# Two attention blocks, a state-space branch and a gated feed-forward layer

A Trainium2 kernel in Tile, and a series of changes to it. Each change is traced through the code, then its result is given.

Every projection runs through `linear`, which streams weight pieces, splits each into `hi` and `lo` on ScalarE and VectorE, and adds three products per 128-row slice into PSUM before an evacuation function reads the sum. Activations are transposed on TensorE and split the same way by `to_split`, which sets one `ready` flag per pair of slices. Attention heads, norms, gates and the state-space parameters are Python generators in `Bg`, which `linear` advances by one step after each slice. The order in which these generators issue instructions fixes who reads whose write, and the framework adds the semaphores for that order. The flags `ready` and `scaled` and the count `live[0]` of the four staging tiles keep the issue order right.

## The inputs

The reference program's inputs, by name, type and shape:

~~~text
x: float32 [1, 256, 2048]
mem: float32 [1, 256, 2048]
norm_g: float32 [2, 2048]
w_in: float32 [2, 2048, 7168]
na_rpb: float32 [2, 6, 15, 31]
mem_norm_g: float32 [2048]
w_mem_kv: float32 [2, 2048, 1024]
w_out: float32 [2, 2048, 2048]
final_g: float32 [2048]
norm1_w_2: float32 [1, 2048]
w_in_2: float32 [1, 2048, 8192]
lam_re_2: float32 [1, 64, 64]
lam_im_2: float32 [1, 64, 64]
log_step_2: float32 [1, 64]
ssm_b_re_2: float32 [1, 64, 64, 16]
ssm_b_im_2: float32 [1, 64, 64, 16]
ssm_c_re_2: float32 [1, 64, 16, 64]
ssm_c_im_2: float32 [1, 64, 16, 64]
ssm_d_2: float32 [1, 1024]
w_glu_2: float32 [1, 1024, 1024]
b_glu_2: float32 [1, 1024]
q_norm_w_2: float32 [1, 64]
k_norm_w_2: float32 [1, 64]
lambda_q1_2: float32 [1, 64]
lambda_k1_2: float32 [1, 64]
lambda_q2_2: float32 [1, 64]
lambda_k2_2: float32 [1, 64]
subln_w_2: float32 [1, 128]
w_proj_ssm_2: float32 [1, 1024, 2048]
w_proj_attn_2: float32 [1, 1024, 2048]
w_out_2: float32 [1, 2048, 2048]
rel_bias_2: float32 [32, 8]
norm2_w_2: float32 [1, 2048]
w_ffn_gate_2: float32 [1, 2048, 5632]
w_ffn_up_2: float32 [1, 2048, 5632]
w_ffn_down_2: float32 [1, 5632, 2048]
~~~

## The kernel

This version passes the check below. Parts that the changes do not touch are left out, as marked.

~~~python
import math
from collections import deque
from contextlib import ExitStack
import numpy as np
import concourse.bass as bass
import concourse.tile as tile
from concourse import mybir
from concourse.masks import make_identity
F32 = mybir.dt.float32
F32R = mybir.dt.float32r
AF = mybir.ActivationFunctionType
ALU = mybir.AluOpType
AX = mybir.AxisListType
PSUM = bass.MemoryType.PSUM
DRAM = bass.MemoryType.DRAM
T = 256
D = 2048
EPS = 1e-6
NEG = -1e30
HD = 128
SCALE = HD ** -0.5
HEADS1 = [("na", h) for h in range(6)] + [("dl", h) for h in range(6)]
LAMBDA_INIT = 0.2
BIG = 2.0 ** 64
GELU_C = math.sqrt(2.0 / math.pi)
MAGIC = 1.5 * 2.0 ** 23
CODY = (6.28125, 0.0019350051879882812, 3.019916050391e-07)
PI_LO = 3.1415925
AHEAD = 3
WBUFS = 5
HALVES = ((0, 6), (6, 11))
class Bg:
    def __init__(self, width):
        self.width = width
        self.now = 0
        self.wait = deque()
        self.live = []
    def add(self, gen, now=False, delay=2):
        if now:
            self.live.append([self.now + delay, gen, 0])
        else:
            self.wait.append((self.now + delay, gen))
    def idle(self):
        return not self.live and not self.wait
    def step(self):
        self.now += 1
        while self.wait and sum(t[2] for t in self.live) < self.width:
            self.live.append([*self.wait.popleft(), 1])
        for t in list(self.live):
            if t[0] <= self.now:
                try:
                    t[0] = self.now + (next(t[1]) or 1)
                except StopIteration:
                    self.live.remove(t)
    def until(self, cond):
        while not cond():
            assert self.live or self.wait
            self.step()
class Split:
    def __init__(self, pool, n, tag):
        self.hi = [pool.tile([128, 2, T], F32R, tag=f"{tag}h{i}", name=f"{tag}h{i}") for i in range(n)]
        self.lo = [pool.tile([128, 2, T], F32R, tag=f"{tag}l{i}", name=f"{tag}l{i}") for i in range(n)]
        self.fresh()
    def fresh(self, scaled=False):
        self.ready = [False] * len(self.hi)
        self.scaled = not scaled
class Stream:
    def __init__(self, nc, plan, wpool, spool):
        self.nc, self.wpool, self.spool = nc, wpool, spool
        self.src = [(w, j) for w in plan for j in range(w.shape[0])]
        self.loaded = deque()
        self.nload = 0
        self.nsplit = 0
        self.pieces = {}
    def load(self, upto):
        while self.nload < min(upto, len(self.src)):
            src, j = self.src[self.nload]
            w = self.wpool.tile([128, 2, 512], F32, tag="w", name="w")
            self.nc.sync.dma_start(out=w, in_=src[j])
            self.loaded.append(w)
            self.nload += 1
    def split(self, upto):
        nc = self.nc
        while self.nsplit < min(upto, len(self.src)):
            self.load(self.nsplit + WBUFS)
            w = self.loaded.popleft()
            hi = self.spool.tile([128, 2, 512], F32R, tag="whi", name="whi")
            lo = self.spool.tile([128, 2, 512], F32R, tag="wlo", name="wlo")
            nc.scalar.copy(hi, w)
            nc.vector.tensor_sub(lo, w, hi.bitcast(F32))
            self.pieces[self.nsplit] = (hi, lo)
            self.nsplit += 1
def build(tc, nc, A, out, upto=99):
    ctx = ExitStack()
    with ctx:
        ctx.enter_context(tc.manual_schedule())
        _build(ctx, tc, nc, A, out, upto)
def _build(ctx, tc, nc, A, out, upto):
    pool = lambda name, bufs=1, **k: ctx.enter_context(tc.tile_pool(name=name, bufs=bufs, **k))
# ... lines 100 to 111 left out
    idn = const.tile([128, 128], F32, name="idn")
    make_identity(nc, idn)
    vec = const.tile([128, A["vecs"].shape[1]], F32, name="vec")
    nc.scalar.dma_start(out=vec, in_=A["vecs"])
    mhalf = const.tile([128, 16], F32, name="mhalf")
    nc.vector.memset(mhalf, -0.5)
    warm = const.tile([128, 1], F32, name="warm")
    nc.scalar.activation(warm, mhalf[:, 0:1], AF.Exp)
    VNG = [vec[:, 0:16], vec[:, 16:32]]
    VMG = vec[:, 32:48]
    VN1 = vec[:, 48:64]
    VN2 = vec[:, 64:80]
    wqk = const.tile([128, 1], F32, name="wqk")
    nc.vector.tensor_tensor(out=wqk, in0=vec[:, 80:81], in1=vec[:, 81:82], op=ALU.mult)
    nc.vector.tensor_scalar(out=wqk, in0=wqk, scalar1=0.125, scalar2=None, op0=ALU.mult)
    sub8 = const.tile([128, 1], F32, name="sub8")
# ... lines 128 to 143 left out
    def att(shape):
        p = att_ps.tile([128, 512], F32, tag="att", name="att")
        n = int(np.prod(shape))
        names = " ".join("abc"[: len(shape)])
        if len(shape) == 1:
            return p[:, 0:n]
        return p[:, 0:n].rearrange(f"p ({names}) -> p {names}", **dict(zip("abc", shape)))
    def linear(src, evac, nk=None):
        n = nk or len(src.hi)
        ps = lin_ps.tile([128, 2, 512], F32, tag="lin", name="lin")
        nkt = 2 * n
        for kt in range(nkt):
            g = kt // 2
            if kt % 2 == 0:
                bg.until(lambda: src.ready[g])
            i = pos[0] // 2
            st.split(i + 1 + AHEAD)
            hi, lo = st.pieces[i]
            j = pos[0] % 2
            for th in range(2):
                xh = src.hi[g][:, kt % 2, th * 128:(th + 1) * 128]
                xl = src.lo[g][:, kt % 2, th * 128:(th + 1) * 128]
                o = ps[:, th, :]
                nc.tensor.matmul(o, xh, hi[:, j, :], start=(kt == 0), stop=False)
                nc.tensor.matmul(o, xh, lo[:, j, :], start=False, stop=False)
                nc.tensor.matmul(o, xl, hi[:, j, :], start=False, stop=(kt == nkt - 1))
            pos[0] += 1
            if j == 1:
                del st.pieces[i]
            if kt == nkt - 1:
                bg.until(lambda: src.scaled)
                evac(ps)
            bg.step()
    def to_split(src, dst, kts, scale):
        ps = att([2, 256])
        for k in range(2):
            for th in range(2):
                nc.tensor.transpose(ps[:, k, th * 128:(th + 1) * 128], src[k][th], idn)
        yield
        g = kts // 2
        hi, lo = dst.hi[g], dst.lo[g]
        if scale is None or isinstance(scale, float) or scale.shape[1] == 1:
            if scale is None:
                nc.scalar.copy(hi, ps)
                nc.vector.tensor_sub(lo, ps, hi.bitcast(F32))
            else:
                nc.scalar.activation(hi, ps, AF.Copy, scale=scale)
                nc.vector.scalar_tensor_tensor(out=lo, in0=ps, scalar=scale, in1=hi.bitcast(F32), op0=ALU.mult, op1=ALU.subtract)
        else:
            sc = [scale[:, kts + k:kts + k + 1] for k in range(2)]
            for k, s in enumerate(sc):
                nc.scalar.activation(hi[:, k, :], ps[:, k, :], AF.Copy, scale=s)
            for k, s in enumerate(sc):
                nc.vector.scalar_tensor_tensor(out=lo[:, k, :], in0=ps[:, k, :], scalar=s, in1=hi[:, k, :].bitcast(F32), op0=ALU.mult, op1=ALU.subtract)
        dst.ready[g] = True
        yield
    def blocks(t, c):
        return [[t[:, th, (c + k) * 128:(c + k + 1) * 128] for th in range(2)] for k in range(2)]
    def sumsq(src, ss, c):
        for th in range(2):
            junk = head_p.tile([128, 512], F32, tag="junk", name="junk")
            nc.scalar.activation(junk, src[:, th, :], AF.Square, accum_out=ss[:, th, c:c + 1])
    def prep(src, c, dst, scale, ss):
        if ss is not None:
            sumsq(src, ss, c)
            yield
        for h in range(2):
            yield from to_split(blocks(src, 2 * h), dst, 4 * c + 2 * h, scale)
    def rstd_of(ss, rs, n, eps):
        m = sm_p.tile([128, 2], F32, tag="ms", name="ms")
        nc.vector.reduce_sum(out=m, in_=ss, axis=AX.X)
        nc.vector.tensor_scalar(out=m, in0=m, scalar1=1.0 / n, scalar2=eps, op0=ALU.mult, op1=ALU.add)
        nc.gpsimd.tensor_tensor(out=rs, in0=m, in1=mhalf[:, 0:2], op=ALU.pow)
    x = [res.tile([128, 2, 512], F32, name=f"x{c}") for c in range(4)]
    hT = Split(res, 8, "hT")
    ss = res.tile([128, 2, 4], F32, name="ss")
    rs = res.tile([128, 2], F32, name="rs")
    rsh = res.tile([128, 2], F32, name="rsh")
    rsf = res.tile([128, 2], F32, name="rsf")
    ssf = res.tile([128, 2, 4], F32, name="ssf")
    a4 = res.tile([128, 2, 2, 32], F32, name="a4")
    def rstd_task(ss, eps=EPS):
        rstd_of(ss, rs, D, eps)
        nc.gpsimd.tensor_scalar(out=rsh, in0=rs, scalar1=0.5, scalar2=None, op0=ALU.mult)
        hT.scaled = True
    b1 = ExitStack()
    p1 = b1.enter_context(tc.tile_pool(name="b1", bufs=1))
    yT = Split(p1, 8, "yT")
    yT.fresh(True)
    hT.fresh(True)
    mkT = [p1.tile([128, 4, 256], F32, name=f"mkT{l}") for l in range(2)]
    mv = [p1.tile([128, 2, 512], F32, name=f"mv{l}") for l in range(2)]
    ssm_ = p1.tile([128, 2, 4], F32, name="ssm_")
    rsm = p1.tile([128, 2], F32, name="rsm")
    live, olive, glive = [0], [0], [0]
    def stage(n=512):
        bg.until(lambda: live[0] < 4)
        live[0] += 1
        return stg_p.tile([128, 2, n], F32, tag="stg", name="stg")
    def release():
        live[0] -= 1
    mem = [stage() for c in range(4)]
    for c in range(4):
        nc.sync.dma_start(out=mem[c], in_=A["mem"][c])
        st.load((2, 4, 5, 5)[c])
    def mem_task():
        for c in range(4):
            yield from prep(mem[c], c, yT, VMG, None)
            sumsq(mem[c], ssm_, c)
            release()
        rstd_of(ssm_, rsm, D, EPS)
        yT.scaled = True
    bg.add(mem_task())
    def between(c):
        fg = bias_p.tile([128, 512], F32, tag="bias", name="fg")
        nc.sync.dma_start(out=fg, in_=A["final_g"][:, c * 512:(c + 1) * 512])
        sumsq(x[c], ssf, c)
        yield
        nc.gpsimd.tensor_tensor(out=x[c][:, 0, :], in0=x[c][:, 0, :], in1=fg, op=ALU.mult)
        nc.vector.tensor_tensor(out=x[c][:, 1, :], in0=x[c][:, 1, :], in1=fg, op=ALU.mult)
        yield 2
        yield from prep(x[c], c, hT, VN1, ss)
        if c == 3:
            rstd_of(ssf, rsf, D, EPS)
            m = sm_p.tile([128, 2], F32, tag="ms", name="ms1")
            nc.vector.reduce_sum(out=m, in_=ss, axis=AX.X)
            nc.vector.tensor_tensor(out=m, in0=m, in1=rsf, op=ALU.mult)
            nc.vector.tensor_tensor(out=m, in0=m, in1=rsf, op=ALU.mult)
            nc.vector.tensor_scalar(out=m, in0=m, scalar1=1.0 / D, scalar2=EPS, op0=ALU.mult, op1=ALU.add)
            nc.gpsimd.tensor_tensor(out=rs, in0=m, in1=mhalf[:, 0:2], op=ALU.pow)
            nc.gpsimd.tensor_tensor(out=rs, in0=rs, in1=rsf, op=ALU.mult)
            nc.gpsimd.tensor_scalar(out=rsh, in0=rs, scalar1=0.5, scalar2=None, op0=ALU.mult)
            hT.scaled = True
    def prep_all(src, dst, scale, task):
        yield 10
        for c in range(4):
            nc.sync.dma_start(out=x[c], in_=A["x"][c])
            yield 2
        yield 4
        for c in range(4):
            yield from prep(src[c], c, dst, scale, ss)
        task()
    def scaled(dst, ps, r):
        nc.scalar.activation(dst[:, 0, :], ps[:, 0, :], AF.Copy, scale=r[:, 0:1])
        nc.vector.tensor_scalar(out=dst[:, 1, :], in0=ps[:, 1, :], scalar1=r[:, 1:2], scalar2=None, op0=ALU.mult)
    def mk_task(l, t):
        for h in range(0, 4, 2):
            ps = att([2, 256])
            for k in range(2):
                for th in range(2):
                    nc.tensor.transpose(ps[:, k, th * 128:(th + 1) * 128], t[:, th, (h + k) * 128:(h + k + 1) * 128], idn)
            yield
            nc.scalar.copy(mkT[l][:, h:h + 2, :], ps)
            yield
        live[0] -= 1
    prep_pool = ExitStack()
    par = ssm_params(nc, tc, prep_pool, A, bg, scratch, head_p, att, idn, a4, stage, release)
    bg.add(par.tasks[0], now=True)
    bg.add(prep_all(x, hT, VNG[0], lambda: rstd_task(ss)), now=True)
    for t in par.tasks[1:]:
        bg.add(t)
    for l in range(2):
        def ev_mk(ps):
            t = stage()
            scaled(t, ps, rsm)
            bg.add(mk_task(l, t), delay=3)
        linear(yT, ev_mk)
        linear(yT, lambda ps: scaled(mv[l], ps, rsm))
    yT.fresh()
    o_p = g_p = cos = sin = None
    def open_b1():
        bg.until(bg.idle)
        prep_pool.close()
        nonlocal o_p, g_p, cos, sin
        o_p = b1.enter_context(tc.tile_pool(name="o", bufs=2))
        g_p = b1.enter_context(tc.tile_pool(name="gt", bufs=1))
        p1 = b1.enter_context(tc.tile_pool(name="b1b", bufs=1))
        cos = p1.tile([128, 2, 64], F32, name="cos")
        sin = p1.tile([128, 2, 128], F32, name="sin")
        nc.sync.dma_start(out=cos, in_=A["cos"])
        nc.sync.dma_start(out=sin, in_=A["sin"])
    def attend(qs, ks, v, o, bias, kT, free):
        b = None
        if bias is not None:
            b = bias_p.tile([128, 2, 256], F32, tag="bias", name="bias")
            nc.sync.dma_start(out=b, in_=bias)
        qk = head_p.tile([128, 2, 256], F32, tag="qk", name="qk")
# ... lines 331 to 344 left out
        for th in range(2):
            nc.tensor.matmul(ps[:, th, :], qk[:, 0, th * 128:(th + 1) * 128], kT, start=True, stop=True)
        yield
        s = head_p.tile([128, 2, 256], F32, tag="s", name="s")
        mx = sm_p.tile([128, 2], F32, tag="mx", name="mx")
        sm = sm_p.tile([128, 2], F32, tag="sm", name="sm")
        if b is not None:
            for th in range(2):
                nc.vector.tensor_tensor_reduce(
# ... lines 354 to 357 left out
        else:
            nc.vector.tensor_reduce(out=mx, in_=ps, axis=AX.X, op=ALU.max, negate=True)
            for th in range(2):
                nc.scalar.activation(s[:, th, :], ps[:, th, :], AF.Exp, bias=mx[:, th:th + 1], scale=1.0, accum_out=sm[:, th:th + 1])
# ... lines 362 to 369 left out
        pT = head_p.tile([128, 2, 256], F32, tag="pT", name="pT")
# ... lines 371 to 380 left out
    def rope(t, n):
        w = n * 128
        for th in range(2):
            tt = t[:, th, 0:w].rearrange("p (u d) -> p u d", d=64)
            t1 = head_p.tile([128, 512], F32, tag="junk", name="rt1")
            t2 = head_p.tile([128, 512], F32, tag="rt", name="rt2")
# ... lines 387 to 396 left out
    for l in range(2):
        S = {}
        O = {}
        def ev_stage(key, nrope=0):
            def ev(ps):
                t = stage()
                S[key] = [t, 0]
                scaled(t, ps, rs)
                if nrope:
                    bg.add(rope(t, nrope))
            return ev
        def use(*keys):
            def f():
                for k in keys:
                    S[k][1] += 1
                    if S[k][1] == S[k][2]:
                        live[0] -= 1
            return f
        def unit(key, u):
            return S[key][0][:, :, u * 128:(u + 1) * 128]
        def cnt(g):
            O[g][1] += 1
        def new_o(g):
            bg.until(lambda: olive[0] < 2)
            olive[0] += 1
            t = o_p.tile([128, 2, 512], F32, tag="o", name="o")
            O[g] = [t, 0]
        def gate_task(g, kg, gt):
            while O[g][1] < 4:
                yield
            for th in range(2):
                nc.vector.scalar_tensor_tensor(out=gt[:, th, :], in0=gt[:, th, :], scalar=rsh[:, th:th + 1], in1=O[g][0][:, th, :], op0=ALU.mult, op1=ALU.mult)
            yield 2
            olive[0] -= 1
            for h in range(2):
                yield from to_split(blocks(gt, 2 * h), yT, 4 * kg + 2 * h, None)
            glive[0] = 0
        def ev_gate(g, kg):
            def ev(ps):
                bg.until(lambda: not glive[0])
                glive[0] = 1
                gt = g_p.tile([128, 2, 512], F32, tag="gt", name="gt")
                for th in range(2):
                    nc.scalar.activation(gt[:, th, :], ps[:, th, :], AF.Tanh, scale=rsh[:, th:th + 1])
                for th in range(2):
                    nc.vector.scalar_tensor_tensor(out=gt[:, th, :], in0=gt[:, th, :], scalar=1.0, in1=ps[:, th, :], op0=ALU.add, op1=ALU.mult)
                bg.add(gate_task(g, kg, gt), delay=4)
            return ev
        def ev_mq(ps):
            t = stage()
            scaled(t, ps, rs)
            S["MQ"] = [t, 0, 4]
            new_o("M")
            for h in range(4):
                bg.add(attend(t[:, :, h * 128:(h + 1) * 128], None, mv[l][:, :, h * 128:(h + 1) * 128],
                              O["M"][0][:, :, h * 128:(h + 1) * 128], None, mkT[l][:, h, :],
                              lambda: (use("MQ")(), cnt("M"))))
        for g in range(3):
            nr = [HEADS1[4 * g][0] == "dl", HEADS1[4 * g + 2][0] == "dl"]
            linear(hT, ev_stage(f"A{g}", 4 * nr[0]))
            def ev_b(ps):
                if o_p is None:
                    open_b1()
                ev_stage(f"B{g}", 2 * nr[1])(ps)
                new_o(g)
                S[f"A{g}"].append(2)
                S[f"B{g}"].append(3)
                for i in range(2):
                    a = unit(f"A{g}", 2 * i), unit(f"A{g}", 2 * i + 1), unit(f"B{g}", 2 + i)
                    bias = A["nab"][l, HEADS1[4 * g + i][1]] if HEADS1[4 * g + i][0] == "na" else A["dlb"]
                    bg.add(attend(*a, O[g][0][:, :, i * 128:(i + 1) * 128], bias, None,
                                  lambda g=g: (use(f"A{g}", f"B{g}")(), cnt(g))))
            def ev_c(ps):
                ev_stage(f"C{g}", 2 * nr[1])(ps)
                S[f"C{g}"].append(2)
                for i in range(2, 4):
                    kq = f"B{g}" if i == 2 else f"C{g}"
                    a = unit(kq, 0), unit(kq, 1), unit(f"C{g}", i)
                    bias = A["nab"][l, HEADS1[4 * g + i][1]] if HEADS1[4 * g + i][0] == "na" else A["dlb"]
                    keys = ("B", "C") if i == 2 else ("C",)
                    bg.add(attend(*a, O[g][0][:, :, i * 128:(i + 1) * 128], bias, None,
                                  lambda g=g, keys=keys: (use(*[k + str(g) for k in keys])(), cnt(g))))
            linear(hT, ev_b)
            if g == 0:
                linear(hT, ev_mq)
            linear(hT, ev_c)
            linear(hT, ev_gate(*((("M", 0), (0, 1), (1, 2))[g])))
        linear(hT, ev_gate(2, 3))
        hT.fresh(True)
        def ev_out(c):
            def ev(ps):
                nc.vector.tensor_add(x[c], x[c], ps)
                if l == 0:
                    bg.add(prep(x[c], c, hT, VNG[1], ss))
                    if c == 3:
                        bg.add(iter_task(lambda: rstd_task(ss)))
                else:
                    bg.add(between(c))
            return ev
        for c in range(4):
            linear(yT, ev_out(c))
        yT.fresh()
    b1.close()
    if upto == 1:
# ... lines 501 to 504 left out
    oy_p = right.enter_context(tc.tile_pool(name="oy", bufs=1, side="right"))
    OA = [oy_p.tile([128, 2, 512], F32, name=f"oa{g}") for g in range(2)]
    UY = [oy_p.tile([128, 512], F32, name=f"uy{q}") for q in range(4)]
    lamv = oy_p.tile([128, 4, 64], F32, name="lamv")
    nlam = res.tile([128, 1], F32, name="nlam")
    left = ExitStack()
    ssm_p = left.enter_context(tc.tile_pool(name="ssm", bufs=1))
    par_p = left.enter_context(tc.tile_pool(name="par", bufs=4))
    gelu_p = left.enter_context(tc.tile_pool(name="gelu", bufs=2))
    scan_p = left.enter_context(tc.tile_pool(name="scan", bufs=3))
    V = ssm_p.tile([128, 2, 32, 64], F32, name="V")
    nc.sync.dma_start(out=lamv, in_=A["lams"])
    def lam_task():
        e = sm_p.tile([128, 2], F32, tag="lam", name="lam")
        for i in range(2):
            j = head_p.tile([128, 64], F32, tag="junk", name="lj")
            nc.vector.tensor_tensor(out=j, in0=lamv[:, 2 * i, :], in1=lamv[:, 2 * i + 1, :], op=ALU.mult)
            nc.vector.reduce_sum(out=e[:, i:i + 1], in_=j, axis=AX.X)
        nc.scalar.activation(e, e, AF.Exp)
        nc.vector.tensor_tensor(out=nlam, in0=e[:, 1:2], in1=e[:, 0:1], op=ALU.subtract)
        nc.vector.tensor_scalar(out=nlam, in0=nlam, scalar1=-LAMBDA_INIT, scalar2=None, op0=ALU.add)
    def ev_u(c):
        def ev(ps):
            t = stage()
            scaled(t, ps, rs)
            bg.add(u_task(c, t), now=True)
        return ev
    def u_task(c, t):
        for q in range(2):
            u = UY[2 * c + q].rearrange("p (b k) -> p b k", k=64)
            for th in range(2):
                nc.vector.transpose(out=u[:, :, th * 32:(th + 1) * 32], in_=t[:, th, q * 256:(q + 1) * 256].rearrange("p (b i) -> p b i", i=32))
            yield
        live[0] -= 1
    def loads(q, kinds):
        tiles = []
        for k in kinds:
            t = par_p.tile([128, 8, 128], F32, tag="par", name="par")
            nc.sync.dma_start(out=t, in_=par.dram[k][q])
            tiles.append(t)
        return tiles
# ... lines 546 to 560 left out
    def scan():
# ... lines 562 to 564 left out
        for k in range(1, 63):
            t = scan_p.tile([128, 2, 2, 32], F32, tag="scan", name="scan")
# ... lines 567 to 573 left out
    def emit_y(q, now):
# ... lines 575 to 579 left out
        for b in range(8):
            nc.tensor.matmul(ps[:, b, :], kk[:, b, :], u[:, b, :], start=True, stop=False)
            nc.tensor.matmul(ps[:, b, :], dr[:, b, :], V[:, 0, 8 * q + b, :], start=False, stop=False)
            nc.tensor.matmul(ps[:, b, :], di[:, b, :], V[:, 1, 8 * q + b, :], start=False, stop=True)
            if b % 3 == 2:
                yield
        if q < 3:
            bg.add(emit_y(q + 1, loads(q + 1, ("k", "dr"))), now=True)
        yield
        y = ps.rearrange("p a b -> p (a b)")
        w = gelu_p.tile([128, 512], F32, tag="gw", name="gw")
# ... lines 591 to 604 left out
    def qknorm(t, n, key):
        w = n * 128
        for th in range(2):
            j = head_p.tile([128, 512], F32, tag="junk", name="qj")
            nc.scalar.activation(j[:, 0:w], t[:, th, 0:w], AF.Square)
            r = sm_p.tile([128, 8], F32, tag="qr", name="qr")
# ... lines 611 to 619 left out
    def diff_head(key, qs, ks, v, o, h, free):
        while key not in normed:
            yield
        yield 2
        b = bias_p.tile([128, 2, 256], F32, tag="bias", name="rb")
        nc.sync.dma_start(out=b, in_=A["relb"][h])
        qk = head_p.tile([128, 2, 256], F32, tag="qk", name="qk")
        ps = att([2, 256])
        for i, a in enumerate((qs, ks)):
            for th in range(2):
                nc.tensor.transpose(ps[:, i, th * 128:(th + 1) * 128], a[:, th, :], idn)
        yield
        nc.scalar.activation(qk[:, 0, :], ps[:, 0, :], AF.Copy, scale=wqk)
        nc.vector.tensor_copy(qk[:, 1, :], ps[:, 1, :])
        yield 2
        e = [head_p.tile([128, 2, 256], F32, tag=t, name="e" + t) for t in ("s", "rt")]
        mx = sm_p.tile([128, 2, 2], F32, tag="mx", name="mx")
        sm = sm_p.tile([128, 2, 2], F32, tag="sm", name="sm")
        for m in range(2):
            ps = att([2, 256])
            for th in range(2):
                nc.tensor.matmul(ps[:, th, :], qk[64 * m:64 * m + 64, 0, th * 128:(th + 1) * 128], qk[64 * m:64 * m + 64, 1, :], start=True, stop=True)
            yield
            for th in range(2):
# ... lines 644 to 651 left out
        r = sm_p.tile([128, 2, 2], F32, tag="rr", name="rr")
# ... lines 653 to 663 left out
        pT = head_p.tile([128, 2, 256], F32, tag="pT", name="pT")
# ... lines 665 to 675 left out
        q = sm_p.tile([128, 2, 2], F32, tag="so", name="so")
        for th in range(2):
            j = head_p.tile([128, 128], F32, tag="junk", name="oj")
# ... lines 679 to 690 left out
    def ev_qkv(key, n, uses):
        def ev(ps):
            t = stage()
            S2[key] = [t, uses]
            scaled(t, ps, rs)
            bg.add(qknorm(t, n, key))
        return ev
# ... lines 698 to 700 left out
        def u(key, i):
            return S2[f"{key}{g}"][0][:, :, i * 128:(i + 1) * 128]
        for i in which:
            a, n, b, m = places[i]
            def free(keys={a, b}):
                for k in keys:
                    e = S2[f"{k}{g}"]
                    e[1] -= 1
                    if e[1] == 0:
                        live[0] -= 1
                hdone[g] += 1
            bg.add(diff_head(f"{a}{g}", u(a, n), u(a, n + 1), u(b, m), OA[g][:, :, i * 128:(i + 1) * 128], 4 * g + i, free))
    gates = {}
    def ev_sig(key):
        def ev(ps):
            t = stage()
            for th in range(2):
                nc.scalar.activation(t[:, th, :], ps[:, th, :], AF.Tanh, scale=rsh[:, th:th + 1])
            gates[key] = t
        return ev
# ... lines 721 to 738 left out
    t_p = left.enter_context(tc.tile_pool(name="t2", bufs=1))
# ... lines 740 to 742 left out
    def ys_task(scale):
        for q in range(4):
            yield from to_split(blocks(y2[q], 0), ysT, 2 * q, scale)
    def ya_task(g):
        while hdone[g] < 4:
            yield
        for h in range(2):
            yield from to_split(blocks(OA[g], 2 * h), yaT, 4 * g + 2 * h, sub8)
    def ev_glu(c):
        def ev(ps):
            bgl = bias_p.tile([128, 512], F32, tag="bias", name="bgl")
            nc.sync.dma_start(out=bgl, in_=A["b_glu"][:, c * 512:(c + 1) * 512])
            for th in range(2):
                z = head_p.tile([128, 512], F32, tag="rt", name="gz")
                nc.vector.tensor_tensor(out=z, in0=ps[:, th, :], in1=bgl, op=ALU.add)
                nc.scalar.activation(z, z, AF.Tanh, scale=0.5)
                for q in range(2):
                    y = y2[2 * c + q][:, th, :]
                    nc.vector.scalar_tensor_tensor(out=y, in0=z[:, q * 256:(q + 1) * 256], scalar=1.0, in1=y, op0=ALU.add, op1=ALU.mult)
        return ev
    bg.add(ys_task(0.5), now=True)
    bg.add(ya_task(0))
    bg.add(ya_task(1))
    linear(hT, ev_sig("s1"))
    linear(ysT, ev_glu(0))
    linear(ysT, ev_glu(1))
    ysT.fresh()
    bg.add(ys_task(0.25), now=True)
    mT = None
    def m_task(j, a, b):
        nc.gpsimd.tensor_tensor(out=a[:, 0, :], in0=a[:, 0, :], in1=b[:, 0, :], op=ALU.add)
        nc.vector.tensor_tensor(out=a[:, 1, :], in0=a[:, 1, :], in1=b[:, 1, :], op=ALU.add)
        yield 2
        live[0] -= 1
        for h in range(2):
            yield from to_split(blocks(a, 2 * h), mT, 4 * j + 2 * h, 0.5)
        live[0] -= 1
    def ev_mix(key, j=None):
        def ev(ps):
            t = gates[key]
            for th in range(2):
                nc.vector.scalar_tensor_tensor(out=t[:, th, :], in0=t[:, th, :], scalar=1.0, in1=ps[:, th, :], op0=ALU.add, op1=ALU.mult)
        return ev
    linear(hT, ev_sig("a1"))
    for j in range(4):
        if j > 1:
            linear(hT, ev_sig(f"s{j}"))
            linear(hT, ev_sig(f"a{j}"))
        linear(ysT, ev_mix(f"s{j}"))
        linear(yaT, ev_mix(f"a{j}"))
        if j == 0:
            bg.until(bg.idle)
            right.close()
            right = ExitStack()
            m_p = right.enter_context(tc.tile_pool(name="mT", bufs=1, side="right"))
            mT = Split(m_p, 8, "mT")
        bg.add(m_task(j, gates[f"s{j}"], gates[f"a{j}"]))
    hT.fresh(True)
    r2h = res.tile([128, 2], F32, name="r2h")
    def rstd2():
        rstd_task(ss)
        nc.gpsimd.tensor_tensor(out=r2h, in0=rs, in1=rsh, op=ALU.mult)
    def ev_out2(c):
        def ev(ps):
            for th in range(2):
                nc.vector.scalar_tensor_tensor(out=x[c][:, th, :], in0=x[c][:, th, :], scalar=rsf[:, th:th + 1], in1=ps[:, th, :], op0=ALU.mult, op1=ALU.add)
            bg.add(prep(x[c], c, hT, VN2, ss))
            if c == 3:
                bg.add(iter_task(rstd2))
        return ev
# ... lines 813 to 816 left out
    act_p = ctx.enter_context(tc.tile_pool(name="act", bufs=1))
    aT = Split(act_p, 12, "aT")
    ff = [None]
    def ev_ffg(ps):
        t = stage()
        for th in range(2):
            nc.scalar.activation(t[:, th, :], ps[:, th, :], AF.Tanh, scale=rsh[:, th:th + 1])
        for th in range(2):
            nc.vector.scalar_tensor_tensor(out=t[:, th, :], in0=t[:, th, :], scalar=1.0, in1=ps[:, th, :], op0=ALU.add, op1=ALU.mult)
        ff[0] = t
    def ff_task(t, i):
        for h in range(2):
            yield from to_split(blocks(t, 2 * h), aT, 4 * i + 2 * h, None)
        live[0] -= 1
    def ev_ffu(i):
        def ev(ps):
            t = ff[0]
            for th in range(2):
                nc.vector.scalar_tensor_tensor(out=t[:, th, :], in0=t[:, th, :], scalar=r2h[:, th:th + 1], in1=ps[:, th, :], op0=ALU.mult, op1=ALU.mult)
            bg.add(ff_task(t, i), delay=3)
        return ev
    def ev_down(c, last):
        def ev(ps):
            for th in range(2):
                nc.vector.tensor_add(x[c][:, th, :], x[c][:, th, :], ps[:, th, :])
                if last:
                    nc.sync.dma_start(out=out[:, th, c * 512:(c + 1) * 512], in_=x[c][:, th, :])
        return ev
    for a, b in HALVES:
        for i in range(b - a):
            linear(hT, ev_ffg)
            linear(hT, ev_ffu(i))
        for c in range(4):
            linear(aT, ev_down(c, b == 11), nk=2 * (b - a))
        aT.fresh()
class ssm_params:
    def __init__(self, nc, tc, stack, A, bg, scratch, head_p, att, idn, a4, stage, release):
        self.dram = {k: [scratch.tile([128, 8, 128], F32, name=f"{k}{q}") for q in range(4)]
                     for k in ("br", "bi", "dr", "di", "k")}
        p = stack.enter_context(tc.tile_pool(name="prep", bufs=1, side="right"))
        raw_p = stack.enter_context(tc.tile_pool(name="praw", bufs=2, side="right"))
        mul = lambda o, a, b: nc.gpsimd.tensor_tensor(out=o, in0=a, in1=b, op=ALU.mult)
        add = lambda o, a, b: nc.vector.tensor_tensor(out=o, in0=a, in1=b, op=ALU.add)
        sub = lambda o, a, b: nc.vector.tensor_tensor(out=o, in0=a, in1=b, op=ALU.subtract)
        par = p.tile([128, 3, 32], F32, name="spar")
        dsk = p.tile([32, 32], F32, name="dsk")
        pr = p.tile([128, 32, 4], F32, name="pr")
        pi = p.tile([128, 32, 4], F32, name="pi")
        fr = p.tile([128, 32], F32, name="fr")
        fi = p.tile([128, 32], F32, name="fi")
        nc.scalar.dma_start(out=par, in_=A["s_par"])
        nc.scalar.dma_start(out=dsk, in_=A["s_d"])
        def small():
            W = {}
            def w(n):
                if n not in W:
                    W[n] = p.tile([128, 32], F32, name="sw_" + n)
                return W[n]
            ts = lambda o, a, s1, s2, o0, o1: nc.vector.tensor_scalar(out=o, in0=a, scalar1=s1, scalar2=s2, op0=o0, op1=o1)
            ts1 = lambda o, a, s1, o0: nc.vector.tensor_scalar(out=o, in0=a, scalar1=s1, scalar2=None, op0=o0)
            stt = lambda o, a, s, b, o0, o1: nc.vector.scalar_tensor_tensor(out=o, in0=a, scalar=s, in1=b, op0=o0, op1=o1)
            li = par[:, 1, :]
            yield 10
            nc.scalar.activation(w("dt"), par[:, 2, :], AF.Exp)
            ts1(w("lr"), par[:, 0, :], -1e-4, ALU.min)
            yield
            mul(w("m"), w("lr"), w("dt"))
            mul(w("ang"), li, w("dt"))
            yield
# ... lines 886 to 929 left out
            ts1(a4[:, 0, 1, :], pi[:, :, 3], -1.0, ALU.mult)
            self.small = True
            yield
        def part(e):
            q, z = e // 2, 4 * (e % 2)
            s = slice(4 * e, 4 * e + 4)
            braw = raw_p.tile([128, 2, 4, 32], F32, tag="braw", name="braw")
            nc.sync.dma_start(out=braw, in_=A["s_b"][e])
            craw = raw_p.tile([128, 2, 4, 32], F32, tag="craw", name="craw")
            nc.sync.dma_start(out=craw, in_=A["s_c"][e])
            yield 3
            while not self.small:
                yield
            if e == 1:
                yield 7
            t1 = head_p.tile([128, 512], F32, tag="rt", name="t1")
            t2 = head_p.tile([128, 512], F32, tag="s", name="t2")
            X = [head_p.tile([128, 4, 4, 32], F32, tag=t, name="X" + t) for t in ("qk", "pT")]
            def muls(out, t, n, ar, ai, br, bi):
                v = t[:, 0:4 * n * 32].rearrange("p (b t c) -> p b t c", b=4, c=32)
                mul(out, ar, br)
                nc.vector.tensor_tensor(out=v, in0=ai, in1=bi, op=ALU.mult)
                return v
            def bc(a, n):
                return a.to_broadcast([128, 4, n, 32])
# ... lines 955 to 958 left out
            B = [x[:, :, 3:4, :] for x in X]
# ... lines 960 to 963 left out
            sub(B[0], B[0], v1)
            add(B[1], B[1], v2)
            P = [t[:, s, 2::-1].rearrange("p b (t o) -> p b t o", o=1).to_broadcast([128, 4, 3, 32]) for t in (pr, pi)]
            bb = [bc(x, 3) for x in B]
            v1 = muls(X[0][:, :, 0:3, :], t1, 3, P[0], P[1], bb[0], bb[1])
            v2 = muls(X[1][:, :, 0:3, :], t2, 3, P[0], P[1], bb[1], bb[0])
            yield 3
            sub(X[0][:, :, 0:3, :], X[0][:, :, 0:3, :], v1)
            add(X[1][:, :, 0:3, :], X[1][:, :, 0:3, :], v2)
            ca_ = stage()
            ca = [ca_[:, r, :].rearrange("p (b t c) -> p b t c", b=4, c=32) for r in range(2)]
            P = [t[:, s, :].rearrange("p b (t o) -> p b t o", o=1).to_broadcast([128, 4, 4, 32]) for t in (pr, pi)]
            c_ = [bc(craw[:, r].rearrange("p b (t c) -> p b t c", t=1), 4) for r in range(2)]
            v1 = muls(ca[0], t1, 4, P[0], P[1], c_[0], c_[1])
            v2 = muls(ca[1], t2, 4, P[0], P[1], c_[1], c_[0])
            yield 4
            add(ca[0], ca[0], v1)
            sub(ca[1], ca[1], v2)
            for r, k in ((0, "br"), (1, "bi")):
                ps = att([4, 128])
                for b in range(4):
                    nc.tensor.transpose(ps[:, b, :], X[r][:, b].rearrange("p t c -> p (t c)"), idn)
                yield
                bt = head_p.tile([128, 4, 128], F32, tag="junk", name="bt")
# ... lines 988 to 998 left out
            kt = head_p.tile([128, 4, 128], F32, tag="junk", name="kt")
# ... lines 1000 to 1010 left out
            nc.scalar.dma_start(out=self.dram["k"][q][:, z:z + 4, :], in_=kt)
        self.small = False
        self.tasks = [small()] + [part(e) for e in range(8)]
def iter_task(f):
    f()
    yield
def token_of():
    j = np.arange(T)
    th, p = j // 128, j % 128
    return th * 128 + (p % 32) * 4 + p // 32
def pack_w(w, cols=None, rows=None):
    if rows is not None:
        w = w[rows]
    if cols is not None:
        w = w[:, cols]
    k, n = w.shape
    return np.ascontiguousarray(w.reshape(k // 256, 2, 128, n // 512, 512).transpose(3, 0, 2, 1, 4))
def cols_in1():
    na = [0, 768, 1536, 2304]
    dl = [3072, 3840, 4608, 5376]
    mq, mg = 6144, 6656
    def c(part, head):
        kind, h = head
        s = (na if kind == "na" else dl)[part] + h * HD
        return np.arange(s, s + HD)
    out = []
    def gates(g):
        return [c(3, HEADS1[4 * g + i]) for i in range(4)]
    for g in range(3):
        h = HEADS1[4 * g:4 * g + 4]
        out += [c(0, h[0]), c(1, h[0]), c(0, h[1]), c(1, h[1])]
        out += [c(0, h[2]), c(1, h[2]), c(2, h[0]), c(2, h[1])]
        if g == 0:
            out.append(np.arange(mq, mq + 512))
        out += [c(0, h[3]), c(1, h[3]), c(2, h[2]), c(2, h[3])]
        out += gates(g - 1) if g else [np.arange(mg, mg + 512)]
    out += gates(2)
    return np.concatenate(out)
def cols_in2():
    def c(part, h):
        return np.arange(1024 * part + h * HD, 1024 * part + (h + 1) * HD)
    out = [np.arange(0, 1024)]
    for g in range(2):
        h = range(4 * g, 4 * g + 4)
        out += [c(1, h[0]), c(2, h[0]), c(1, h[1]), c(2, h[1])]
        out += [c(1, h[2]), c(2, h[2]), c(3, h[0]), c(3, h[1])]
        out += [c(1, h[3]), c(2, h[3]), c(3, h[2]), c(3, h[3])]
    for j in range(4):
        out += [np.arange(4096 + 512 * j, 4608 + 512 * j), np.arange(6144 + 512 * j, 6656 + 512 * j)]
    return np.concatenate(out)
ROWS_OUT1 = np.concatenate([np.arange(1536, 2048), np.arange(0, 1536)])
def tok_pairs(b, tok):
    b = b[..., tok, :][..., tok]
    return np.ascontiguousarray(np.moveaxis(b.reshape(*b.shape[:-2], 2, 128, T), -3, -2))
def pack_x(x, tok):
    x = x.reshape(T, D)
    if tok is not None:
        x = x[tok]
    return np.ascontiguousarray(x.reshape(2, 128, 4, 512).transpose(2, 1, 0, 3))
def pv(v):
    return np.asarray(v).reshape(-1, 128).T
def layout(inp):
# ... lines 1073 to 1075 left out
    a["x"] = pack_x(inp["x"], tok)
    a["mem"] = pack_x(inp["mem"], None)
    a["w_mem"] = np.stack([pack_w(inp["w_mem_kv"][l]) for l in range(2)])
    cols = cols_in1()
    a["w_in1"] = np.stack([pack_w(inp["w_in"][l], cols=cols) for l in range(2)])
    a["w_out1"] = np.stack([pack_w(inp["w_out"][l], rows=ROWS_OUT1) for l in range(2)])
    i = np.arange(T)
    r, c = i // 64, i % 64
    cs = np.clip(c - 8, 0, 48)
# ... lines 1085 to 1092 left out
    a["dlb"] = tok_pairs(ln[m], tok)
    inv = (np.float32(10000.0) ** (-np.arange(64, dtype=np.float32) / np.float32(64))).astype(np.float32)
    ang = (tok.astype(np.float32)[:, None] * inv[None, :]).astype(np.float32)
    cs_, sn_ = np.cos(ang), np.sin(ang)
    a["cos"] = np.ascontiguousarray(cs_.reshape(2, 128, 64).transpose(1, 0, 2)).astype(np.float32)
    a["sin"] = np.ascontiguousarray(np.concatenate([-sn_, sn_], 1).reshape(2, 128, 128).transpose(1, 0, 2)).astype(np.float32)
    a["vecs"] = np.ascontiguousarray(np.concatenate(
        [pv(inp["norm_g"][0]), pv(inp["norm_g"][1]), pv(inp["mem_norm_g"]), pv(inp["norm1_w_2"][0]), pv(inp["norm2_w_2"][0]),
         pv(np.tile(inp["q_norm_w_2"][0], 2)), pv(np.tile(inp["k_norm_w_2"][0], 2)), pv(inp["subln_w_2"][0])], 1))
# ... lines 1102 to 1117 left out
    def per_state(v):
        return np.asarray(v).reshape(32, 2, 64).transpose(1, 2, 0).reshape(128, 32)
# ... lines 1120 to 1122 left out
    def blockdiag(re, im):
        z = np.zeros((2, 64, 2, 32, 2, 16), np.float32)
        for r, v in enumerate((re, im)):
            v = v.reshape(32, 2, 64, 16)
            for g in range(2):
                z[g, :, r, :, g, :] = v[:, g].transpose(1, 0, 2)
        return np.ascontiguousarray(z.reshape(128, 2, 8, 4, 32).transpose(2, 0, 1, 3, 4))
# ... lines 1130 to 1132 left out
def kernel(**inputs):
# ... lines 1134 to 1137 left out
    aps = {k: nc.dram_tensor(f"in_{k}", v.shape, mybir.dt.from_np(v.dtype), kind="ExternalInput").ap()
           for k, v in arrays.items()}
    out = nc.dram_tensor("out_0", (128, 2, D), F32, kind="ExternalOutput").ap()
# ... lines 1141 to 1146 left out
~~~

## The check

Each version is built for the chip and then run in the instruction-level simulator with its race detector on. The run must end, and the outputs must be finite and agree with the reference within bounds. A version can fail by a data race (a PSUM bank conflict among them), a semaphore race, a deadlock, NaN or inf, wrong values, a read of memory that it has not written, or a refusal by the build. The simulator fills memory that was never written with NaN and refuses most reads of bytes that still belong to an earlier tile. Tile gives a tile its slot at its first write; tiles of one tag take their slots in the order in which the code first writes them, while other ready work may be reordered; a deadlock over slots is found when the kernel is built.

## Change 1, to the kernel above

~~~diff
--- before.py
+++ after.py
@@ -306,7 +306,7 @@
         def ev_mk(ps):
             t = stage()
             scaled(t, ps, rsm)
-            bg.add(mk_task(l, t), delay=3)
+            bg.add(mk_task(l, t))
         linear(yT, ev_mk)
         linear(yT, lambda ps: scaled(mv[l], ps, rsm))
     yT.fresh()
@@ -631,7 +631,7 @@
         yield
         nc.scalar.activation(qk[:, 0, :], ps[:, 0, :], AF.Copy, scale=wqk)
         nc.vector.tensor_copy(qk[:, 1, :], ps[:, 1, :])
-        yield 2
+        yield
         e = [head_p.tile([128, 2, 256], F32, tag=t, name="e" + t) for t in ("s", "rt")]
         mx = sm_p.tile([128, 2, 2], F32, tag="mx", name="mx")
         sm = sm_p.tile([128, 2, 2], F32, tag="sm", name="sm")
@@ -833,7 +833,7 @@
             t = ff[0]
             for th in range(2):
                 nc.vector.scalar_tensor_tensor(out=t[:, th, :], in0=t[:, th, :], scalar=r2h[:, th:th + 1], in1=ps[:, th, :], op0=ALU.mult, op1=ALU.mult)
-            bg.add(ff_task(t, i), delay=3)
+            bg.add(ff_task(t, i))
         return ev
     def ev_down(c, last):
         def ev(ps):
@@ -967,7 +967,7 @@
             bb = [bc(x, 3) for x in B]
             v1 = muls(X[0][:, :, 0:3, :], t1, 3, P[0], P[1], bb[0], bb[1])
             v2 = muls(X[1][:, :, 0:3, :], t2, 3, P[0], P[1], bb[1], bb[0])
-            yield 3
+            yield 2
             sub(X[0][:, :, 0:3, :], X[0][:, :, 0:3, :], v1)
             add(X[1][:, :, 0:3, :], X[1][:, :, 0:3, :], v2)
             ca_ = stage()
@@ -976,7 +976,7 @@
             c_ = [bc(craw[:, r].rearrange("p b (t c) -> p b t c", t=1), 4) for r in range(2)]
             v1 = muls(ca[0], t1, 4, P[0], P[1], c_[0], c_[1])
             v2 = muls(ca[1], t2, 4, P[0], P[1], c_[1], c_[0])
-            yield 4
+            yield 2
             add(ca[0], ca[0], v1)
             sub(ca[1], ca[1], v2)
             for r, k in ((0, "br"), (1, "bi")):
@@ -1033,15 +1033,13 @@
         kind, h = head
         s = (na if kind == "na" else dl)[part] + h * HD
         return np.arange(s, s + HD)
-    out = []
+    out = [np.arange(mq, mq + 512)]
     def gates(g):
         return [c(3, HEADS1[4 * g + i]) for i in range(4)]
     for g in range(3):
         h = HEADS1[4 * g:4 * g + 4]
         out += [c(0, h[0]), c(1, h[0]), c(0, h[1]), c(1, h[1])]
         out += [c(0, h[2]), c(1, h[2]), c(2, h[0]), c(2, h[1])]
-        if g == 0:
-            out.append(np.arange(mq, mq + 512))
         out += [c(0, h[3]), c(1, h[3]), c(2, h[2]), c(2, h[3])]
         out += gates(g - 1) if g else [np.arange(mg, mg + 512)]
     out += gates(2)
~~~

The change shortens several background delays in `mk_task`, `diff_head`, `ff_task` and `part`, and moves the `mq` columns to the front of the list that `cols_in1` returns. Two things are to be checked: whether every call of `stage()` inside `part` finds `live[0]` below 4, and whether the column order of `w_in1` matches the order in which the `linear` calls consume the weight stream.

`part` takes `ca_` through `stage()`, which calls `bg.until(lambda: live[0] < 4)`. The two lines that now read `yield 2` move that call, in the same part or in a later one, to an earlier step. Met at a count of 4, it would step `Bg` from inside the running generator, which Python refuses. This guard can stop the build, but it writes no number, so the second place stands on its own.

`pack_w` cuts the columns into blocks of 512 in list order, and `pos[0]` only counts up, so no `linear` call names its block. The calls for `g == 0` begin with `A0`, `ev_b`, `ev_mq`, `ev_c`. The list now begins with `mq`, then the blocks for `A0`, `B0` and `C0`. `A0` is multiplied by the `mq` columns, `ev_b` receives the columns of `A0`, and `ev_mq` those of `B0`. From `ev_c` on the order agrees again.

All blocks have 512 columns, so the new order gives the build nothing to refuse. In both layers, heads 0 to 2 and the memory heads compute with wrong queries, keys or values, and the output is finite but wrong.

Verdict: it gives wrong values.

Result: the version gave wrong values.

~~~text
output 0 (1, 256, 2048): relative error 1.319e+00 (under 2e-2 is asked for); farthest at (0, 243, 1769): -48.9410514831543 for 31.082345962524414
~~~

## Change 2, to the kernel above

~~~diff
--- before.py
+++ after.py
@@ -61,9 +61,8 @@
         self.hi = [pool.tile([128, 2, T], F32R, tag=f"{tag}h{i}", name=f"{tag}h{i}") for i in range(n)]
         self.lo = [pool.tile([128, 2, T], F32R, tag=f"{tag}l{i}", name=f"{tag}l{i}") for i in range(n)]
         self.fresh()
-    def fresh(self, scaled=False):
+    def fresh(self):
         self.ready = [False] * len(self.hi)
-        self.scaled = not scaled
 class Stream:
     def __init__(self, nc, plan, wpool, spool):
         self.nc, self.wpool, self.spool = nc, wpool, spool
@@ -171,7 +170,6 @@
             if j == 1:
                 del st.pieces[i]
             if kt == nkt - 1:
-                bg.until(lambda: src.scaled)
                 evac(ps)
             bg.step()
     def to_split(src, dst, kts, scale):
@@ -225,12 +223,9 @@
     def rstd_task(ss, eps=EPS):
         rstd_of(ss, rs, D, eps)
         nc.gpsimd.tensor_scalar(out=rsh, in0=rs, scalar1=0.5, scalar2=None, op0=ALU.mult)
-        hT.scaled = True
     b1 = ExitStack()
     p1 = b1.enter_context(tc.tile_pool(name="b1", bufs=1))
     yT = Split(p1, 8, "yT")
-    yT.fresh(True)
-    hT.fresh(True)
     mkT = [p1.tile([128, 4, 256], F32, name=f"mkT{l}") for l in range(2)]
     mv = [p1.tile([128, 2, 512], F32, name=f"mv{l}") for l in range(2)]
     ssm_ = p1.tile([128, 2, 4], F32, name="ssm_")
@@ -249,10 +244,11 @@
     def mem_task():
         for c in range(4):
             yield from prep(mem[c], c, yT, VMG, None)
+        for c in range(4):
             sumsq(mem[c], ssm_, c)
             release()
+            yield
         rstd_of(ssm_, rsm, D, EPS)
-        yT.scaled = True
     bg.add(mem_task())
     def between(c):
         fg = bias_p.tile([128, 512], F32, tag="bias", name="fg")
@@ -273,7 +269,6 @@
             nc.gpsimd.tensor_tensor(out=rs, in0=m, in1=mhalf[:, 0:2], op=ALU.pow)
             nc.gpsimd.tensor_tensor(out=rs, in0=rs, in1=rsf, op=ALU.mult)
             nc.gpsimd.tensor_scalar(out=rsh, in0=rs, scalar1=0.5, scalar2=None, op0=ALU.mult)
-            hT.scaled = True
     def prep_all(src, dst, scale, task):
         yield 10
         for c in range(4):
@@ -306,7 +301,7 @@
         def ev_mk(ps):
             t = stage()
             scaled(t, ps, rsm)
-            bg.add(mk_task(l, t), delay=3)
+            bg.add(mk_task(l, t))
         linear(yT, ev_mk)
         linear(yT, lambda ps: scaled(mv[l], ps, rsm))
     yT.fresh()
@@ -482,7 +477,7 @@
             linear(hT, ev_c)
             linear(hT, ev_gate(*((("M", 0), (0, 1), (1, 2))[g])))
         linear(hT, ev_gate(2, 3))
-        hT.fresh(True)
+        hT.fresh()
         def ev_out(c):
             def ev(ps):
                 nc.vector.tensor_add(x[c], x[c], ps)
@@ -631,7 +626,7 @@
         yield
         nc.scalar.activation(qk[:, 0, :], ps[:, 0, :], AF.Copy, scale=wqk)
         nc.vector.tensor_copy(qk[:, 1, :], ps[:, 1, :])
-        yield 2
+        yield
         e = [head_p.tile([128, 2, 256], F32, tag=t, name="e" + t) for t in ("s", "rt")]
         mx = sm_p.tile([128, 2, 2], F32, tag="mx", name="mx")
         sm = sm_p.tile([128, 2, 2], F32, tag="sm", name="sm")
@@ -797,7 +792,7 @@
             m_p = right.enter_context(tc.tile_pool(name="mT", bufs=1, side="right"))
             mT = Split(m_p, 8, "mT")
         bg.add(m_task(j, gates[f"s{j}"], gates[f"a{j}"]))
-    hT.fresh(True)
+    hT.fresh()
     r2h = res.tile([128, 2], F32, name="r2h")
     def rstd2():
         rstd_task(ss)
@@ -833,7 +828,7 @@
             t = ff[0]
             for th in range(2):
                 nc.vector.scalar_tensor_tensor(out=t[:, th, :], in0=t[:, th, :], scalar=r2h[:, th:th + 1], in1=ps[:, th, :], op0=ALU.mult, op1=ALU.mult)
-            bg.add(ff_task(t, i), delay=3)
+            bg.add(ff_task(t, i))
         return ev
     def ev_down(c, last):
         def ev(ps):
~~~

The change removes the `scaled` flag and its wait in `linear`, moves the `sumsq` and `release` calls of `mem_task` behind all four `prep` calls, and shortens three delays. Two things are to be checked: whether `rstd_of` writes `rsm` before the first evacuation of `linear(yT, ev_mk)` reads it, and whether `rs` and `rsh` hold the current layer's values when each first evacuation from `hT` reads them.

`mem_task` heads the queue with delay 2 and first runs at step 2. Group `j` of `yT` is transposed at step 2+2j and evacuated at 3+2j. `linear(yT, ev_mk)` starts `kt` 0 at step 3 and steps once per `kt`; `ready[g]` is set just in time, so `kt` 15 calls `evac(ps)` at step 18.

The fourth `prep` ends in step 18. There `mem_task` now issues only `sumsq` and `release()` for `mem[0]`, then yields. The other three sums fall in steps 19, 20 and 21, and `rstd_of(ssm_, rsm, D, EPS)` in step 22. The first `release()` lets `stage()` through, and `scaled(t, ps, rsm)` reads `rsm` with no write of it issued. No dependency can order a read behind a later write, so never-written bytes are read.

For `rs` and `rsh`, let the last `ev_out` or `ev_out2` run at step N. `iter_task` runs by N+8 even with one task slot, and `between(3)` writes at N+10; the next evacuation from `hT` comes no sooner than N+16. `prep_all` finishes at step 44, before the first evacuation from `hT`. That place holds, but `rsm` breaks first.

Verdict: it reads memory that it has not written, or goes out of bounds.

Result: the version read memory that it had not written, or went out of bounds.

~~~text
RuntimeError: Attempt to read data for sbuf tensor rsm_155 (id: 59) accessed memory that's uninitialized
~~~

## Change 3, to the kernel above

This one passes the check and is taken as given; a later change starts from it.

~~~diff
--- before.py
+++ after.py
@@ -306,7 +306,7 @@
         def ev_mk(ps):
             t = stage()
             scaled(t, ps, rsm)
-            bg.add(mk_task(l, t), delay=3)
+            bg.add(mk_task(l, t))
         linear(yT, ev_mk)
         linear(yT, lambda ps: scaled(mv[l], ps, rsm))
     yT.fresh()
@@ -631,7 +631,7 @@
         yield
         nc.scalar.activation(qk[:, 0, :], ps[:, 0, :], AF.Copy, scale=wqk)
         nc.vector.tensor_copy(qk[:, 1, :], ps[:, 1, :])
-        yield 2
+        yield
         e = [head_p.tile([128, 2, 256], F32, tag=t, name="e" + t) for t in ("s", "rt")]
         mx = sm_p.tile([128, 2, 2], F32, tag="mx", name="mx")
         sm = sm_p.tile([128, 2, 2], F32, tag="sm", name="sm")
@@ -833,7 +833,7 @@
             t = ff[0]
             for th in range(2):
                 nc.vector.scalar_tensor_tensor(out=t[:, th, :], in0=t[:, th, :], scalar=r2h[:, th:th + 1], in1=ps[:, th, :], op0=ALU.mult, op1=ALU.mult)
-            bg.add(ff_task(t, i), delay=3)
+            bg.add(ff_task(t, i))
         return ev
     def ev_down(c, last):
         def ev(ps):
~~~

## Change 4, to the kernel above

~~~diff
--- before.py
+++ after.py
@@ -171,7 +171,6 @@
             if j == 1:
                 del st.pieces[i]
             if kt == nkt - 1:
-                bg.until(lambda: src.scaled)
                 evac(ps)
             bg.step()
     def to_split(src, dst, kts, scale):
@@ -225,12 +224,9 @@
     def rstd_task(ss, eps=EPS):
         rstd_of(ss, rs, D, eps)
         nc.gpsimd.tensor_scalar(out=rsh, in0=rs, scalar1=0.5, scalar2=None, op0=ALU.mult)
-        hT.scaled = True
     b1 = ExitStack()
     p1 = b1.enter_context(tc.tile_pool(name="b1", bufs=1))
     yT = Split(p1, 8, "yT")
-    yT.fresh(True)
-    hT.fresh(True)
     mkT = [p1.tile([128, 4, 256], F32, name=f"mkT{l}") for l in range(2)]
     mv = [p1.tile([128, 2, 512], F32, name=f"mv{l}") for l in range(2)]
     ssm_ = p1.tile([128, 2, 4], F32, name="ssm_")
@@ -248,11 +244,9 @@
         st.load((2, 4, 5, 5)[c])
     def mem_task():
         for c in range(4):
-            yield from prep(mem[c], c, yT, VMG, None)
-            sumsq(mem[c], ssm_, c)
+            yield from prep(mem[c], c, yT, VMG, ssm_)
             release()
         rstd_of(ssm_, rsm, D, EPS)
-        yT.scaled = True
     bg.add(mem_task())
     def between(c):
         fg = bias_p.tile([128, 512], F32, tag="bias", name="fg")
~~~

The change removes the wait on `src.scaled` in `linear` and some of the code that sets the flag, and lets `prep` compute the `ssm_` sums in `mem_task` before its transposes. Two things are to be checked: whether `iter_task` updates `rs` and `rsh` before the next evacuation from `hT` reads them, and whether `rsm` is written before `ev_mk` reads it.

Let the evacuation with `c == 3` in `ev_out` or `ev_out2` run at step N. It queues `prep(x[3], …)` and right behind it `iter_task`. `prep` runs from N+2 and has five yields, so it leaves at N+7; even with one task slot `iter_task` runs by N+8, after the last `sumsq`. The next `linear` from `hT` has 16 slices and steps once per slice, so its `evac(ps)` comes no sooner than N+16. `between(3)` issues `rs` and `rsh` at N+10. For layer 0, `prep_all` finishes at step 44, while four `linear` calls from `yT` take 64 steps first. Each write precedes its readers.

With `ssm_` passed, `prep` has five yields per chunk. Chunk `c` sums at step 2+5c and makes its groups ready at 4+5c and 6+5c. `linear(yT, ev_mk)` waits for the even groups and reaches `kt` 14 at step 21. The `bg.step()` closing that slice is step 22, where `mem_task` calls `rstd_of(ssm_, rsm, D, EPS)`. `evac(ps)` follows in `kt` 15, so `rsm` is written before `ev_mk` reads it.

Verdict: it passes the check.

Result: the version passed the check.

## Change 5, on top of change 3

~~~diff
--- before.py
+++ after.py
@@ -61,9 +61,8 @@
         self.hi = [pool.tile([128, 2, T], F32R, tag=f"{tag}h{i}", name=f"{tag}h{i}") for i in range(n)]
         self.lo = [pool.tile([128, 2, T], F32R, tag=f"{tag}l{i}", name=f"{tag}l{i}") for i in range(n)]
         self.fresh()
-    def fresh(self, scaled=False):
+    def fresh(self):
         self.ready = [False] * len(self.hi)
-        self.scaled = not scaled
 class Stream:
     def __init__(self, nc, plan, wpool, spool):
         self.nc, self.wpool, self.spool = nc, wpool, spool
@@ -171,7 +170,6 @@
             if j == 1:
                 del st.pieces[i]
             if kt == nkt - 1:
-                bg.until(lambda: src.scaled)
                 evac(ps)
             bg.step()
     def to_split(src, dst, kts, scale):
@@ -225,12 +223,9 @@
     def rstd_task(ss, eps=EPS):
         rstd_of(ss, rs, D, eps)
         nc.gpsimd.tensor_scalar(out=rsh, in0=rs, scalar1=0.5, scalar2=None, op0=ALU.mult)
-        hT.scaled = True
     b1 = ExitStack()
     p1 = b1.enter_context(tc.tile_pool(name="b1", bufs=1))
     yT = Split(p1, 8, "yT")
-    yT.fresh(True)
-    hT.fresh(True)
     mkT = [p1.tile([128, 4, 256], F32, name=f"mkT{l}") for l in range(2)]
     mv = [p1.tile([128, 2, 512], F32, name=f"mv{l}") for l in range(2)]
     ssm_ = p1.tile([128, 2, 4], F32, name="ssm_")
@@ -273,7 +268,6 @@
             nc.gpsimd.tensor_tensor(out=rs, in0=m, in1=mhalf[:, 0:2], op=ALU.pow)
             nc.gpsimd.tensor_tensor(out=rs, in0=rs, in1=rsf, op=ALU.mult)
             nc.gpsimd.tensor_scalar(out=rsh, in0=rs, scalar1=0.5, scalar2=None, op0=ALU.mult)
-            hT.scaled = True
     def prep_all(src, dst, scale, task):
         yield 10
         for c in range(4):
@@ -482,7 +476,7 @@
             linear(hT, ev_c)
             linear(hT, ev_gate(*((("M", 0), (0, 1), (1, 2))[g])))
         linear(hT, ev_gate(2, 3))
-        hT.fresh(True)
+        hT.fresh()
         def ev_out(c):
             def ev(ps):
                 nc.vector.tensor_add(x[c], x[c], ps)
@@ -797,7 +791,7 @@
             m_p = right.enter_context(tc.tile_pool(name="mT", bufs=1, side="right"))
             mT = Split(m_p, 8, "mT")
         bg.add(m_task(j, gates[f"s{j}"], gates[f"a{j}"]))
-    hT.fresh(True)
+    hT.fresh()
     r2h = res.tile([128, 2], F32, name="r2h")
     def rstd2():
         rstd_task(ss)
~~~

The change removes the `scaled` flag from `Split` with every place that sets it but one in `mem_task`, and the wait on it in `linear`, leaving only the `ready` flags. Two things are to be checked: whether `mem_task` issues the write of `rsm` before `ev_mk` reads it, and whether `iter_task` issues `rstd_task` and `rstd2` before the evacuations that read `rs`, `rsh` and `r2h`.

`mem_task` is first in the queue and starts at step 2. Group `j` of `yT` is transposed at step 2+2j and made ready at 3+2j, and each chunk's `sumsq` shares a step with the next chunk's first transposes. After the last group, ready at step 17, step 18 issues `sumsq(mem[3], ssm_, 3)` and `rstd_of(ssm_, rsm, D, EPS)`. `linear(yT, ev_mk)` starts `kt` 0 at step 3 with one step per slice, so the `bg.step()` closing `kt` 14 is step 18. `evac(ps)` in `kt` 15 comes after it and reads a written `rsm`. The line `yT.scaled = True` kept in `mem_task` sets an attribute that nothing reads.

Let the evacuation with `c == 3` fall at step N. `prep(x[3], …)` runs from N+2 to N+7, and `iter_task`, queued behind it, runs by N+8 even with one task slot. It issues `rs` and `rsh`, and with `rstd2` also `r2h`. A `linear` from `hT` spends 15 steps before its evacuation, which comes no sooner than N+16. `ev_ffu` reads `r2h` one `linear` later still. `between(3)` issues `rs` and `rsh` at N+10, and `prep_all` finishes at step 44, within the 64 steps that the four `linear` calls from `yT` take. Every read follows its write.

Verdict: it passes the check.

Result: the version passed the check.
